# A change to a kernel

A Trainium2 kernel in raw Bass. Each change is traced through the code before it is run; then its result is given, and at the end why.

## The inputs

From the reference program:

~~~python
D_MODEL = 1024
BATCH = 1
SEQ = 128
DEPTH = 1
DEC_BATCH = 1
DEC_SEQ = 512
PAST_LEN = 256
GRID_W = 64
CONV_WIDTH = 512
CONV_K = 3
NA_HEADS = 8
NA_HEAD_DIM = 64
NA_WIDTH = NA_HEADS * NA_HEAD_DIM
WIN_H = 8
WIN_W = 16
COL_BLOCK = 16
COL_BAND = 32
PEER_HEADS = 8
PEER_KEY_DIM = 256
N_KEYS = 128
N_EXPERTS = N_KEYS * N_KEYS
PEER_TOPK = 16
PEER_BLOCK = 128
LN_EPS = 1e-5
NEG_INF = -1e30
ALPHA = (2 * DEPTH) ** 0.25
BETA = (8 * DEPTH) ** -0.25
IN_COLS = 3 * CONV_WIDTH + 3 * NA_WIDTH + 2 * D_MODEL
IN_SPLITS = (CONV_WIDTH, 2 * CONV_WIDTH, 3 * CONV_WIDTH,
             3 * CONV_WIDTH + NA_WIDTH, 3 * CONV_WIDTH + 2 * NA_WIDTH,
             3 * CONV_WIDTH + 3 * NA_WIDTH, 3 * CONV_WIDTH + 3 * NA_WIDTH + D_MODEL)
kernel_name = "hybrid_flow_shortconv_natten_peer_step"
_drawn_inputs = setup_inputs
def setup_inputs(seed: int = 0) -> dict:
    key = jax.random.key(seed)
    ks = jax.random.split(key, 24)
    def nrm(k, shape, s):
        return jax.random.normal(k, shape, jnp.float32) * s
    cache_shape = (DEC_BATCH, DEPTH, PAST_LEN, NA_HEADS, NA_HEAD_DIM)
    return {
        'x_prompt': nrm(ks[0], (BATCH, SEQ, D_MODEL), 1.0),
        'x_sample': nrm(ks[1], (DEC_BATCH, DEC_SEQ, D_MODEL), 1.0),
        'cache_k': nrm(ks[2], cache_shape, 1.0),
        'cache_v': nrm(ks[3], cache_shape, 1.0),
        'c': nrm(ks[4], (DEC_BATCH, D_MODEL), 1.0),
        'c_ctx': nrm(ks[5], (D_MODEL,), 1.0),
        'w_ada': nrm(ks[6], (DEPTH, D_MODEL, 6 * D_MODEL), 0.5 * D_MODEL ** -0.5),
        'b_ada': nrm(ks[7], (DEPTH, 6 * D_MODEL), 0.02),
        'w_in': nrm(ks[8], (DEPTH, D_MODEL, IN_COLS), D_MODEL ** -0.5),
        'conv_w': nrm(ks[9], (DEPTH, CONV_K, CONV_WIDTH), CONV_K ** -0.5),
        'w_conv_out': nrm(ks[10], (DEPTH, CONV_WIDTH, D_MODEL), CONV_WIDTH ** -0.5),
        'w_na_out': nrm(ks[11], (DEPTH, NA_WIDTH, D_MODEL), NA_WIDTH ** -0.5),
        'rpb': nrm(ks[12], (DEPTH, NA_HEADS, 2 * WIN_H - 1, 2 * WIN_W - 1), 0.1),
        'w_o': nrm(ks[13], (DEPTH, D_MODEL, D_MODEL), BETA * D_MODEL ** -0.5),
        'ln1_g': 1.0 + nrm(ks[14], (DEPTH, D_MODEL), 0.02),
        'ln1_b': nrm(ks[15], (DEPTH, D_MODEL), 0.02),
        'w_query': nrm(ks[16], (DEPTH, D_MODEL, PEER_HEADS * PEER_KEY_DIM), D_MODEL ** -0.5),
        'sub_keys': nrm(ks[17], (DEPTH, PEER_HEADS, 2, N_KEYS, PEER_KEY_DIM // 2), (PEER_KEY_DIM // 2) ** -0.5),
        'expert_u': nrm(ks[18], (DEPTH, N_EXPERTS, D_MODEL), D_MODEL ** -0.5),
        'expert_v': nrm(ks[19], (DEPTH, N_EXPERTS, D_MODEL), BETA),
        'ln2_g': 1.0 + nrm(ks[20], (DEPTH, D_MODEL), 0.02),
        'ln2_b': nrm(ks[21], (DEPTH, D_MODEL), 0.02),
    }
def setup_inputs(seed=0):
    import zlib
    import numpy as np
    out = dict(_drawn_inputs(seed))
    spreads = {}
    factors = {'cache_k': 7.762, 'cache_v': 6.773, 'rpb': 64.0, 'ln2_g': 8.702, 'ln2_b': 8.108}
    for name, (base, spread) in spreads.items():
        noise = np.random.default_rng([zlib.crc32(name.encode()), seed]).standard_normal(out[name].shape)
        drawn = base * np.exp(spread * noise) if base else spread * noise
        out[name] = __import__('jax').numpy.asarray(drawn.astype(out[name].dtype))
    for name, factor in factors.items():
        out[name] = (out[name] * factor).astype(out[name].dtype)
    return out
~~~

## The kernel

This version passes the check below. Parts that the changes do not touch are left out, as marked.

~~~python
from contextlib import ExitStack
import numpy as np
import concourse.bass as bass
from concourse import mybir
ALU = mybir.AluOpType
ACT = mybir.ActivationFunctionType
AX = mybir.AxisListType.X
F32 = mybir.dt.float32
U32 = mybir.dt.uint32
P = 128
D = 1024
KD = D // P
CTX, LAT = 128, 512
NT = CTX + LAT
TILES = NT // P
SECTIONS = ((0, CTX), (CTX, LAT))
GRID_W, ROWS = 64, 8
PAST = 256
HEADS, HD = 8, 64
WIN_W, COL_BLOCK, COL_BAND = 16, 16, 32
WIDE = COL_BLOCK + COL_BAND
BLOCKS = GRID_W // COL_BLOCK
RPB_H, RPB_W = 15, 31
PEER_HEADS, TOPK, NKEYS = 8, 16, 128
# ... lines 25 to 28 left out
GROUP = 8
# ... lines 30 to 35 left out
HALF = 512
MERGE = ("gconv", "gna", "branch")
# ... lines 38 to 41 left out
ORDER = (0, 1, 3, 4, 2)
TURN = {e: n for n, e in enumerate(ORDER)}
ENDING = (0, 1, 2, 3, 4)
DENSE = (3, 4)
GATHERED = 3
DTOK = len(DENSE) * P
KEYHALF = NKEYS // 2
STREAM = 2 * NKEYS
RING = 4
BATCH = 8
# ... lines 52 to 80 left out
PROJ = (0, 2, 1, 5, 3, 4)
ADA_AFTER = ((), (4,), (5,), (6,), (7,), ())
LATE_ADA, LAST_ADA = (8, 9), (10, 11)
WHOLE, CONV_IN = (5, 3, 4), (0, 2, 1)
PROJ_AT = tuple(range(6)) + tuple(6 + 4 * n for n in range(4))
PROJ_CTX, PROJ_QKV = 6, PROJ_AT[-1]
PIECE_AFTER = {0: 1, 1: 2, 2: 3, 4: 4, 5: 5, 6: 6, 8: 7, 9: 8, 10: 9, 12: 10, 13: 11}
CONV_AFTER = {2: 0, 6: 1, 10: 2, 14: 3}
# ... lines 89 to 94 stand in the diff
    out = [("ctx", b, 0, 0) for b in range(2)]
    out += [("lat", hp, j, par) for hp in range(HEADS // 2) for j in range(BLOCKS) for par in range(2)]
# ... lines 97 to 105 left out
def backbone(nc, x_prompt, x_sample, xT, ck_T, cache_v, c_T, w_ada, b_ada, w_in, convw_T, w_branch,
# ... lines 107 to 109 left out
    mods_d = nc.dram_tensor("mods_d", (2, 6 * D), F32, kind="Internal").ap()
    x1_d = nc.dram_tensor("x1_d", (NT, D), F32, kind="Internal").ap()
    u2_d = nc.dram_tensor("u2_d", (NT, D), F32, kind="Internal").ap()
    def rows(prompt, sample, e):
        return prompt[0] if e == 0 else sample[0, (e - 1) * P:e * P, :]
    with ExitStack() as ctx:
        def sem(name):
            return ctx.enter_context(nc.semaphore(name))
        arena = ctx.enter_context(nc.sbuf_tensor("arena", [P, 53184], F32))
        psum = ctx.enter_context(nc.psum_tensor("psum", [P, 8 * HALF], F32))
        def bank(b, n=1):
            return psum[:, b * HALF:(b + n) * HALF]
# ... lines 122 to 131 left out
        W, W_FLAT, W_PARTS = [[at(o, *shape) for o in W_AT] for shape in ((KD, HALF), (KD * HALF,), (4, KD * P))]
        UR = [at(12288 + 1024 * i, D) for i in range(GROUP)]
        UT = at(20480, KD, NT)
        Aq, Bk, Cy = at(25600, 4, NT), at(28160, 4, NT), at(30720, 4, NT)
        YNA = [at(33280, 4, CTX), at(33792, 4, LAT)]
        CT = at(33792, 4, CTX)
        VB = at(35840, 2 * BLOCKS, HALF)
        MODS = at(35840, 6 * D)[0:2, :]
        CK = at(39936, 4, PAST)
        CV = at(40960, 2, HALF)
        WB = at(41984, HEADS, ROWS, WIDE)
        SK = at(45056, 2 * PEER_HEADS, NKEYS)
        XC, CG = [[at(4096 * i + o, HALF) for i in range(2)] for o in (3072, 3584)]
        V = [at(17408, 1, HALF), at(33792, TILES - 1, HALF)]
        KTOK = at(17920, HALF)
        S = [[at(12288 + HALF * i, HALF) for i in range(2)], [at(8192 + HALF * i, HALF) for i in range(4)]]
        PT = [[at(13312 + HALF * i, HALF) for i in range(2)], [at(10240 + HALF * i, HALF) for i in range(4)]]
        PRM = [[at(12288 + 1024 * i, D) for i in range(5)],
               [at(35840 + 1024 * i, D) for i in range(5)]]
        XB = [at(17408, D), at(43008, D)]
# ... lines 152 to 154 left out
        H = at(25600, KEYHALF, DTOK)
        RINGS = [at(8192 + 1024 * i, D) for i in range(RING)]
        XR = [at(18432, D)] + [at(40960 + 1024 * (e % 2), D) for e in range(1, TILES)]
        U2 = [at(19456, D)] + [at(29696 + 1024 * (e % 2), D) for e in range(1, TILES)]
# ... lines 159 to 162 left out
        U2B = [at(47104, D), at(44032, D), at(47104, D)]
# ... lines 164 to 167 left out
        HOT_I = [at(8192, BATCH, NKEYS), UT[:, :, 4 * P:5 * P]]
# ... lines 169 to 180 left out
        LEFT = keep(HEADS, ROWS, COL_BAND)
        IDN = keep(P)
        IDXF = keep(2 * PEER_HEADS * TOPK)
        EID, GATE, DOTS = [keep(HK).bitcast(U32)], [keep(HK)], [keep(HK)]
        RIGHT_LOW = at(small[0], HEADS // 2, ROWS, COL_BAND)
# ... lines 186 to 190 left out
        MODT, CONVW, MASK, IOTA = keep(16, 2), keep(4, 3), keep(3, COL_BAND), keep(NKEYS)
# ... lines 192 to 202 left out
        UPPER_UT, UPPER_PARTS, PART = 32, 40, 3072
        PARTS_AT = 41984
# ... lines 205 to 212 left out
        def bias_of(h, j):
            if j == 0:
                own = LEFT[:, h, :, :]
            elif j < BLOCKS - 1:
                off = BAND_START[j] - j * COL_BLOCK + COL_BLOCK
                own = WB[:, h, :, off:off + COL_BAND]
            elif h < HEADS // 2:
                own = RIGHT_LOW[:, h, :, :]
# ... lines 221 to 223 left out
            return own.rearrange("p (a r) c -> p a r c", a=2)
        w_land = [sem(f"w_land{i}") for i in range(WSLOTS + 1)]
        part_land = [[sem(f"{kind}_land{c}") for c in range(4)] for kind in MERGE]
        consts_in, x_in, bias_in, ctx_in = sem("consts_in"), sem("x_in"), sem("bias_in"), sem("ctx_in")
        bada_in, keys_in = sem("bada_in"), sem("keys_in")
        cond_in, ada_out, ada_summed = sem("cond_in"), sem("ada_out"), sem("ada_summed")
        silu_step, ada_done, mod_added, modt_done, modt_ready = (
            sem("silu_step"), sem("ada_done"), sem("mod_added"), sem("modt_done"), sem("modt_ready"))
        u_ready, mods_out = sem("u_ready"), sem("mods_out")
        proj_done, proj_out, conv_step = sem("proj_done"), sem("proj_out"), sem("conv_step")
        kt_done, kt_out, cache_out, band_in = sem("kt_done"), sem("kt_out"), sem("cache_out"), sem("band_in")
        sc_done, s_scaled, win_step, max_done, exp_done = (
            sem("sc_done"), sem("s_scaled"), sem("win_step"), sem("max_done"), sem("exp_done"))
        bias_masked, prob_done = sem("bias_masked"), sem("prob_done")
        recip_done, norm_done, pt_done, pt_out, pv_done, po_out = (
            sem("recip_done"), sem("norm_done"), sem("pt_done"), sem("pt_out"), sem("pv_done"), sem("po_out"))
        gates_done, merge_done, sig_out, merge_step = (
            sem("gates_done"), sem("merge_done"), sem("sig_out"), sem("merge_step"))
        prm_in = [sem("prm_in0"), sem("prm_in1")]
        xb_in = sem("xb_in")
        store_out = [sem("store_out0"), sem("store_out1")]
        wo_done, ln_step, sqrt_done, ut_done, ut_out = (
# ... lines 246 to 252 stand in the diff
        gelu_done, weighed = sem("gelu_done"), sem("weighed")
        fin_step, fsqrt_done = sem("fin_step"), sem("fsqrt_done")
        y_out = sem("y_out")
        ctx_u2_in, late_u2_in = sem("ctx_u2_in"), sem("late_u2_in")
        ring_in, ring_out = [sem(f"ring_in{i}") for i in range(RING)], sem("ring_out")
        dgelu_out, spread_done, spread_out = sem("dgelu_out"), sem("spread_done"), sem("spread_out")
        hot_i, hot_j, dense_done = sem("hot_i"), sem("hot_j"), sem("dense_done")
        gated, placed = sem("gated"), sem("placed")
        product, ranks_set = sem("product"), sem("ranks_set")
        zero_set, rank_done, rank_out = sem("zero_set"), sem("rank_done"), sem("rank_out")
        cols_ready, summed = sem("cols_ready"), sem("summed")
        sum_land = u_land + [sem(f"sum_land{i}") for i in range(1, RING)]
        loads = weight_loads()
        slot_of, before, last, counts, landed = {}, {}, {}, [0] * (WSLOTS + 1), {}
# ... lines 267 to 276 left out
        def freed_by(key):
# ... lines 278 to 286 left out
            if kind == "out":
                return wo_done, 1 if key[1] == 0 else TILES
# ... lines 289 to 305 left out
        def pt_buf(n):
            return PT[0][n] if n < 2 else PT[1][n % 4]
# ... lines 308 to 315 stand in the diff
            for dst, src in zip(PRM2[s], (mods_d[s:s + 1, 5 * D:6 * D], ln2_g[0:1, :], ln2_b[0:1, :])):
                eng.dma_start(dst, src.partition_broadcast(P)).then_inc(prm2_in, 16)
# ... lines 318 to 321 left out
        def landings():
# ... lines 323 to 325 left out
            fetched += [("sum", 1, q, sum_slot(q)) for q in range(ROUND * GATE_ROUNDS)]
            fetched += [("score", 2, k, k % GROUP) for k in range(first, HK)]
            fetched += [("sum", 1, q, sum_slot(q)) for q in range(ROUND * GATE_ROUNDS, HK)]
# ... lines 329 to 338 left out
        def _(sp):
            sp.wait_ge(cond_in, 48)
            for key in loads:
                if key == ("conv", 1, 1):
                    sp.wait_ge(proj_out, PROJ_AT[6 + 1])
                    sp.wait_ge(mods_out, 32)
# ... lines 345 to 353 left out
                dst, done = W_FLAT[slot_of[key]], w_land[slot_of[key]]
                if key[0] in MERGE and key[2] == 1:
                    if key[0] == "gconv":
                        for c in range(4):
                            sp.wait_ge(gates_done, 8 * key[1] + c + 1)
                            part = slice(c * KD * P, (c + 1) * KD * P)
                            for i, block in ((0, 6), (1, 8)):
                                own = W_PARTS[slot_of[MERGE[i], key[1], 1]]
                                sp.dma_start(own[:, c, :], w_in[block + 1, :, part]).then_inc(part_land[i][c], 16)
                            sp.wait_ge(merge_done, 8 * key[1] + c + 1)
                            own = W_PARTS[slot_of["branch", key[1], 1]]
                            sp.dma_start(own[:, c, :], w_branch[1, :, part]).then_inc(part_land[2][c], 16)
                    continue
                if before[key]:
                    sp.wait_ge(*freed_by(before[key]))
                kind = key[0]
                if kind == "ada":
                    sp.dma_start(dst, w_ada[key[1]]).then_inc(done, 16)
                elif kind == "in":
                    sp.dma_start(dst, w_in[key[2]]).then_inc(done, 16)
                elif kind == "conv":
                    part = slice(key[2] * KD * P, (key[2] + 1) * KD * P)
                    for i, block in enumerate(CONV_IN):
                        sp.dma_start(W_PARTS[slot_of[key]][:, i, :], w_in[block, :, part]).then_inc(done, 16)
                elif kind in ("gconv", "gna"):
                    i = MERGE.index(kind)
                    if key[1] == 0:
                        sp.dma_start(dst, w_in[6 + 2 * i]).then_inc(done, 16)
                    else:
                        early = slice(0, 3 * KD * P)
                        sp.dma_start(dst[:, early], w_in[6 + 2 * i, :, early]).then_inc(done, 16)
                        sp.wait_ge(conv_step, 14 + CONV_OPS * (3 + i))
                        sp.dma_start(dst[:, 3 * KD * P:], w_in[6 + 2 * i, :, 3 * KD * P:]).then_inc(part_land[i][3], 16)
                elif kind == "branch":
                    sp.dma_start(dst, w_branch[key[2]]).then_inc(done, 16)
                elif kind == "out":
                    sp.dma_start(dst, w_o[key[2]]).then_inc(done, 16)
                else:
                    sp.dma_start(dst, w_query[key[2]]).then_inc(done, 16)
# ... lines 393 to 401 stand in the diff
                    sp.wait_ge(q_done, 4 * TILES)
                    all_stored(sp)
                if n == 2 * RING:
                    sp.wait_ge(mods_out, 32)
                    load_x1(sp, 0)
                    load_norm(sp, 0)
                if n == STORE_AT:
                    store_y(0)
                if n == NKEYS:
                    sp.wait_ge(placed, BATCHES)
                if n == NKEYS + 1:
                    sp.wait_ge(summed, GATE_ROUNDS)
                if n >= RING:
                    sp.wait_ge(ring_out, n - RING + 1)
# ... lines 416 to 419 left out
                sp.dma_start(RINGS[n % RING], src).then_inc(ring_in[n % RING], 16)
            for e in ENDING[1:]:
                store_y(e)
            sp.wait_ge(y_out, 16 * TILES)
            sp.wait_ge(cache_out, 32)
        @block.gpsimd
        def _(pool):
            pool.dma_start(MODS, b_ada[0:1, :].partition_broadcast(2)).then_inc(bada_in, 16)
            pool.wait_ge(cond_in, 48)
            for k in range(KD):
                pool.dma_start(UT[:, k, :], xT[k * P:(k + 1) * P, :]).then_inc(x_in, 16)
# ... lines 431 to 437 left out
            def mask_bias(out, h0, h1, j):
                off = BAND_START[j] - j * COL_BLOCK + COL_BLOCK
                mask = MASK[:, MASK_OF[j]:MASK_OF[j] + 1, :].unsqueeze(1).to_broadcast([P, h1 - h0, ROWS, COL_BAND])
                pool.tensor_tensor(out, WB[:, h0:h1, :, off:off + COL_BAND], mask, ALU.add).then_inc(bias_masked, 1)
            pool.wait_ge(kt_out, 1)
            pool.dma_start(new_k[0, 0].rearrange("t h d -> t (h d)"), KTOK).then_inc(cache_out, 16)
# ... lines 444 to 449 stand in the diff
                pool.indirect_dma_start(slot, None, table[0], bass.IndirectOffsetOnAxis(ap=number, axis=0)).then_inc(land, 16)
            def fetch(table, numbers, slots, lands, b0):
# ... lines 452 to 491 left out
            def last_values():
                pool.wait_ge(summed, ROUNDS)
                for k in range(BESIDE, HK):
                    pool.wait_ge(v_free, HK + k - 7)
                    pool.wait_ge(ring_out, NKEYS + 1 + PACED_FROM + PACE * (k - BESIDE) // (HK - BESIDE))
                    if k // GROUP % 2 == 0:
# ... lines 498 to 505 stand in the diff
                    fetch_row(expert_v, EID[0][:, k:k + 1], UR[k % GROUP], v_land[k % GROUP])
                pool.wait_ge(v_free, HK + GROUP)
# ... lines 508 to 512 left out
            pool.wait_ge(mod_added, mod_adds(11))
            pool.dma_start(mods_d[:, 5 * D:6 * D], MODS[:, 5 * D:6 * D]).then_inc(mods_out, 16)
# ... lines 515 to 522 left out
            for i, half in enumerate(RIGHT_HIGH):
                h0 = HEADS // 2 + 2 * i
                for h in (h0, h0 + 1):
                    raw = WB[:, h, :, 0:COL_BAND].rearrange("p (a r) c -> p a r c", a=2)
                    mask = MASK[:, 2:3, :].unsqueeze(1).to_broadcast([P, 2, ROWS // 2, COL_BAND])
                    pool.tensor_tensor(bias_of(h, BLOCKS - 1), raw, mask, ALU.add).then_inc(bias_masked, 1)
# ... lines 529 to 532 left out
            pool.wait_ge(store_out[0], 32)
            pool.dma_start(U2B[0], u2_d[0:P, :]).then_inc(ctx_u2_in, 16)
# ... lines 535 to 537 left out
                fetch_row(expert_u, EID[0][:, k:k + 1], UR[k % GROUP], u_land[k % GROUP])
            first_values()
# ... lines 540 to 545 stand in the diff
            for k in range(GROUP * SCORED_GROUPS, GROUP * SCORED_GROUPS + GROUP):
                pool.wait_ge(summed, LAST_SUM[k % GROUP] + 1)
# ... lines 548 to 552 left out
        def _(pe):
            def ada(g):
                w = weights(pe, ("ada", g))
                if g >= LATE_ADA[0] + 2:
                    pe.wait_ge(mod_added, mod_adds(g - 2))
# ... lines 558 to 564 left out
            def ada_sum(g):
                pe.wait_ge(ada_out, g + 1)
                if g >= 2:
                    pe.wait_ge(mod_added, mod_adds(g - 2))
                pe.matmul(sum_bank(g)[0:2, :], SEL, PARTS4[g % 2], start=True, stop=True).then_inc(ada_summed, 1)
            def project(s, n):
# ... lines 571 to 575 left out
                if s == 0:
# ... lines 577 to 579 left out
                    for c in range(1 if values else 4):
                        for k in range(KD):
# ... lines 582 to 585 left out
                            else:
                                own = w[:, k, c, :] if g in CONV_IN else w[:, k, c * P:(c + 1) * P]
# ... lines 588 to 602 left out
            def project_piece(m):
                c, i = divmod(m, len(CONV_IN))
                weights(pe, ("conv", 1, c))
                own = W_PARTS[slot_of["conv", 1, c]][:, i, :].rearrange("p (k n) -> p k n", n=P)
# ... lines 607 to 785 left out
            def value_half(n, d):
                own = H[:, n, d * P:(d + 1) * P] if n < KEYHALF else upper(n - KEYHALF, 1)[:, d, :]
# ... lines 788 to 798 left out
            def section(s):
                t0, n_tok = SECTIONS[s]
                tok = slice(t0, t0 + n_tok)
                for hf in range(2):
                    for c in range(4):
# ... lines 804 to 807 left out
                        for k in range(KD):
                            pe.matmul(bank(0)[:, 0:n_tok], wc[:, k, :], UT[:, k, tok], start=k == 0, stop=k == KD - 1)
                        wn = merge_weights(pe, "gna", s, hf, c)
                        for k in range(KD):
                            mm = pe.matmul(bank(1)[:, 0:n_tok], wn[:, k, :], UT[:, k, tok], start=k == 0,
                                           stop=k == KD - 1)
                        mm.then_inc(gates_done, 1)
                        if d >= 1:
                            pe.wait_ge(merge_step, 2 * d - 1)
# ... lines 817 to 821 left out
                        for k in range(4):
                            mm = pe.matmul(bank(3)[:, 0:n_tok], wb[:, 4 + k, :], YNA[s][:, k, :], start=k == 0,
# ... lines 824 to 842 stand in the diff
                            mm = pe.matmul(bank(2 * (e % 2) + hf), MT[s][:, k, loc], w[:, k, :], start=k == 0,
                                           stop=k == KD - 1)
                    mm.then_inc(wo_done, 1)
                    if e > tiles[0]:
                        turn_u2(e - 1)
                if s == 0:
                    for g in LAST_ADA:
                        ada(g)
                    turn_u2(0)
# ... lines 852 to 858 stand in the diff
                    if i >= 2:
                        if i >= 6:
# ... lines 861 to 867 left out
                for i in range(4 * tiles[0], 4 * tiles[-1] + 4):
                    e, qg = ORDER[i // 4], i % 4
                    w = weights(pe, ("query", s, qg))
                    pe.wait_ge(ut_out, e + 1)
                    if i >= 2:
                        pe.wait_ge(q_out, i - 1)
                    for c in range(4):
                        for k in range(KD):
                            mm = pe.matmul(bank(i % 2)[:, c * P:(c + 1) * P], w[:, k, c * P:(c + 1) * P],
                                           UT[:, k, e * P:(e + 1) * P], start=k == 0, stop=k == KD - 1)
                    mm.then_inc(q_done, 1)
                    if i == 4:
                        turn_u2(tiles[-1])
                    if i > 4 * tiles[0]:
                        key_scores(i - 1)
                key_scores(4 * tiles[-1] + 3)
# ... lines 884 to 907 left out
        def _(act):
# ... lines 909 to 919 left out
            for i in range(PROJ_CTX):
# ... lines 921 to 926 left out
                if PROJ[i] == 5:
                    dst, src = V[0][:, 0, :], bank(i % 2)
                else:
                    dst = {0: Aq, 2: Bk, 1: Cy, 3: Aq, 4: Bk}[PROJ[i]][:, :, 0:CTX]
                    src = bank(i % 2).rearrange("p (c t) -> p c t", t=P)
                act.activation(dst, src, ACT.Copy).then_inc(proj_out, 1)
            def take_projection():
                for i in range(PROJ_CTX, PROJ_QKV):
# ... lines 935 to 937 left out
                    if WHOLE[n] == 5:
                        dst = V[1][:, c, :]
                    else:
                        dst = {3: Aq, 4: Bk}[WHOLE[n]][:, c, CTX:NT]
                    if WHOLE[n] == 3:
                        dst = dst.rearrange("p (j r c) -> p r j c", j=BLOCKS, r=ROWS)
# ... lines 944 to 947 left out
            def take_piece(m):
# ... lines 949 to 952 left out
                dst = (XC[c % 2], CG[c % 2], Cy[:, c, CTX:NT])[i]
# ... lines 954 to 956 left out
            def scale(n):
# ... lines 958 to 960 left out
                if UNITS[n][0] == "ctx":
                    dst, src = s_buf(n), bank(n)
                else:
                    dst, src = s_buf(n)[:, PAST:HALF], unit_bank(6, n)
# ... lines 965 to 977 left out
            def take_out(n):
# ... lines 979 to 983 left out
                if kind == "ctx":
                    own = slice(HD * a, HD * a + HD)
                    act.activation(YNA[0][own], src[own].rearrange("p (a b) -> p a b", a=4),
                                   ACT.Copy).then_inc(po_out, 1)
                else:
                    dst = YNA[1][:, a, :].rearrange("p (r c) -> p r c", c=GRID_W)[:, :, j * COL_BLOCK:(j + 1) * COL_BLOCK]
# ... lines 990 to 1023 left out
            def normalise(n):
                act.wait_ge(recip_done, n + 1)
                act.activation(s_buf(n), s_buf(n), ACT.Copy, scale=RINV[:, n % 3, 0:1]).then_inc(prob_done, 1)
# ... lines 1027 to 1029 left out
            def load_x(e):
                act.dma_start(XB[min(e, 1)], rows(x_prompt, x_sample, e)).then_inc(xb_in, 16)
            def section(s):
# ... lines 1033 to 1037 left out
                own = mods_d[s:s + 1, :]
                for n, row in ((0, own[:, 2 * D:3 * D]), (1, ln1_g[0:1, :]), (2, ln1_b[0:1, :]),
                               (3, own[:, 4 * D:5 * D]), (4, own[:, 3 * D:4 * D])):
                    act.dma_start(PRM[s][n], row.partition_broadcast(P)).then_inc(prm_in[s], 16)
                for i in range(8):
                    d = 8 * s + i
                    act.wait_ge(gates_done, d + 1)
                    if d >= 1:
                        act.wait_ge(merge_step, 2 * d)
                    src = bank(0, 2).rearrange("p (a b) -> p a b", a=2)[:, :, 0:n_tok]
                    act.activation(SG[s], src, ACT.Sigmoid).then_inc(sig_out, 1)
                    if s == 1 and i == WEIGH_STEP:
                        weigh(0)
                if s == 0:
                    act.wait_ge(cache_out, 32)
# ... lines 1053 to 1059 stand in the diff
                    if s == 0:
# ... lines 1061 to 1078 stand in the diff
                    if i >= 2:
                        act.wait_ge(ss_done, i - 1)
                    act.activation(QT[s][i % 2], bank(i % 2).rearrange("p (c t) -> p c t", t=P), ACT.Copy
# ... lines 1082 to 1085 left out
                keep_scores(4 * tiles[-1] + 3)
# ... lines 1087 to 1089 left out
            def expert_gelu(m):
                act.wait_ge(ring_out, 2 * m + 2)
                if m in FREED_BY_RANK:
                    act.wait_ge(topk_step, 80 * (TURN[FREED_BY_RANK[m]] + 1))
# ... lines 1094 to 1100 stand in the diff
                if m == (KEYHALF + UPPER_PARTS) // 2:
                    act.wait_ge(pick_step, PICKED[2])
                if m < KEYHALF // 2:
                    dst, src = H[:, 2 * m:2 * m + 2, :], bank(m % 4).rearrange("p (a b) -> p a b", a=2)
                else:
                    dst, src = upper(2 * m - KEYHALF, 2), bank(m % 4).rearrange("p (a b) -> p a b", a=4)
                act.activation(dst, src, ACT.Gelu).then_inc(dgelu_out, 1)
            def gate_hot(i):
                d, t0 = divmod(i * BATCH, P)
                act.wait_ge(hot_i, i + 1)
                for t in range(BATCH):
                    own = HOT_I[i % 2][:, t, :]
                    act.activation(own, own, ACT.Copy, scale=SPREAD[DENSE[d]][:, 2, t0 + t:t0 + t + 1]
                                   ).then_inc(gated, 1)
            def take_numbers():
                act.wait_ge(rank_done, 1)
                act.activation(by_round(BY_PICK[0]), by_quad(bank(5)[:, 0:P]), ACT.Copy).then_inc(rank_out, 1)
            def take_weights():
                act.wait_ge(rank_done, 2)
                act.activation(by_round(BY_PICK[1]), by_quad(bank(4)[:, 0:P]), ACT.Copy).then_inc(rank_out, 1)
# ... lines 1121 to 1124 left out
            def take_spread(e):
                d = DENSE.index(e)
                act.wait_ge(spread_done, d + 1)
                act.activation(SPREAD[e], bank(5 - d)[:, 0:3 * P].rearrange("p (a b) -> p a b", a=3), ACT.Copy
# ... lines 1129 to 1159 left out
        def _(dve):
# ... lines 1161 to 1178 left out
            def add_mods(g):
                dve.wait_ge(ada_summed, g + 1)
                own = MODS[:, g * HALF:(g + 1) * HALF]
# ... lines 1182 to 1196 left out
            def convolve():
                own = slice(0, CTX)
# ... lines 1199 to 1215 left out
            def convolve_piece(c):
                base, h, ct, bg = 14 + CONV_OPS * c, XC[c % 2], CG[c % 2], Cy[:, c, CTX:NT]
# ... lines 1218 to 1262 left out
            def score(e, lo, hi):
                for k in range(lo, hi):
                    b = k % GROUP
                    dve.wait_ge(u_land[b], LANDED["score", e, k])
                    dve.tensor_tensor_reduce(UR[b], UR[b], U2B[e], 1.0, 0.0, ALU.mult, ALU.add,
                                             DOTS[e % 2][:, k:k + 1]).then_inc(u_free, 1)
            def context_attention():
# ... lines 1270 to 1275 left out
                dve.wait_ge(mod_added, mod_adds(9))
                dve.tensor_scalar(MODS[:, 4 * D:5 * D], MODS[:, 4 * D:5 * D], 1.0, None, ALU.add).then_inc(mod_added, 1)
# ... lines 1278 to 1290 left out
            def route(e, part):
                base = PICKED[e] - PICKS_OF[e]
                val = VAL.rearrange("p (h s k) -> p h s k", s=2, k=TOPK)
                numbered = NUMBERED.rearrange("p (h s k) -> p h s k", s=2, k=TOPK)
                cube = [P, PEER_HEADS, TOPK, TOPK]
                if part == 0:
# ... lines 1297 to 1307 stand in the diff
                if part or e:
                    dve.wait_ge(pick_step, base + ROUTE_AT[part])
                step = [base + ROUTE_AT[part]]
# ... lines 1311 to 1319 left out
                digits = DIGITS[e] if e in DENSE else (AF, BF)
                gate = DGATE[e] if e in DENSE else GATE[e % 2]
# ... lines 1322 to 1372 left out
                else:
                    if e == 1:
                        done(dve.scalar_tensor_tensor(PICKS, AF, float(NKEYS), BF, ALU.mult, ALU.add))
                        settle()
                        done(dve.tensor_copy(EID[1], PICKS))
                    elif e not in DENSE:
                        done(dve.scalar_tensor_tensor(EID[e % 2], AF, float(NKEYS), BF, ALU.mult, ALU.add))
                    dve.wait_ge(gexp_done, TURN[e] + 1)
                    done(dve.tensor_reduce(GSUM, smax, AX, ALU.add))
# ... lines 1382 to 1384 left out
                    done(dve.tensor_tensor(gate.rearrange("p (h k) -> p h k", k=TOPK), smax,
                                           GSUM.unsqueeze(2).to_broadcast([P, PEER_HEADS, TOPK]), ALU.mult))
                assert step[0] == base + (ROUTE_AT[part + 1] if part < PARTS - 1 else PICKS_OF[e]), (part, step[0] - base)
            def section(s):
                n_tok = SECTIONS[s][1]
                tiles = (0,) if s == 0 else (1, 2, 3, 4)
                for i in range(8):
# ... lines 1392 to 1395 left out
                    dve.tensor_tensor(sg, sg, bank(2, 2).rearrange("p (a b) -> p a b", a=2)[:, :, 0:n_tok],
                                      ALU.mult).then_inc(merge_step, 1)
                    dve.wait_ge(merge_step, 2 * d + 1)
# ... lines 1399 to 1422 stand in the diff
                    for g in LAST_ADA:
                        add_mods(g)
            def rank_keys(e, qg):
                si = 4 * TURN[e] + qg
# ... lines 1427 to 1450 left out
            def begin_finish(e):
                prm, base, x1 = PRM2[min(e, 1)], FIN * e, X1B[e]
                y = {0: YS, 1: YS, 2: YS_LATE, 3: bank(2, 2), 4: bank(4, 2)}[e]
                if e in DENSE:
                    dve.wait_ge(dense_done, DENSE.index(e) + 1)
# ... lines 1456 to 1516 left out
            def hot(i):
# ... lines 1518 to 1525 left out
                for dst, keys, done in ((HOT_I, keys_i, hot_i), (HOT_J, keys_j, hot_j)):
                    dve.tensor_tensor(dst[i % 2], keys.to_broadcast(full), IOTA.unsqueeze(1).to_broadcast(full),
                                      ALU.is_equal).then_inc(done, 1)
            def gate_products(i):
# ... lines 1530 to 1533 left out
                own = H[:, :, cols]
                dve.tensor_tensor(own, src[:, 0:KEYHALF, :], own, ALU.mult)
                own = at(0, UPPER_UT, DTOK)[:, :, cols]
                dve.tensor_tensor(own, src[:, KEYHALF:KEYHALF + UPPER_UT, :], own, ALU.mult)
                own = UT[:, d:KD:2, 0:2 * P].rearrange("p q (c t) -> p c q t", c=2)[:, :, :, t0:t0 + BATCH]
                gate = src[:, KEYHALF + UPPER_UT:KEYHALF + UPPER_PARTS, :].rearrange("p (c q) t -> p c q t", c=2)
                dve.tensor_tensor(own, gate, own, ALU.mult)
                own = at(PARTS_AT, 3, PART)[:, :, 0:8 * DTOK].rearrange("p a (q t) -> p a q t", q=8)[:, :, :, cols]
                gate = src[:, KEYHALF + UPPER_PARTS:NKEYS, :].rearrange("p (a q) t -> p a q t", a=3)
                dve.tensor_tensor(own, gate, own, ALU.mult).then_inc(product, 1)
# ... lines 1544 to 1553 left out
            dve.wait_ge(ctx_u2_in, 16)
            context_rows(FIRST_ROWS)
# ... lines 1556 to 1562 stand in the diff
                    + [(rank_keys, 4, qg) for qg in range(4)] + [(route, 4, part) for part in range(PARTS)]
                    + [(rank_keys, 2, qg) for qg in range(4)] + [(route, 2, part) for part in range(PARTS)]):
# ... lines 1565 to 1573 left out
            dve.wait_ge(q_done, 4 * TILES)
# ... lines 1575 to 1587 left out
LNS = 11
FIN = 9
# ... lines 1590 to 1592 left out
PICKS_OF = [ROUTE_AT[-1] + {1: 1, 3: -1, 4: -1}.get(e, 0) for e in range(TILES)]
PICKED = {e: sum(PICKS_OF[a] for a in ORDER[:n + 1]) for n, e in enumerate(ORDER)}
# ... lines 1595 to 1607 left out
PACE = NKEYS - RING - 2 - PACED_FROM
assert (HK - BESIDE) % (2 * GROUP) == 0 and BESIDE % (2 * GROUP) == 0 and GATE_ROUNDS % 4 == 0
# ... lines 1610 to 1619 stand in the diff
def bias_at():
    p, h, i, w = np.ogrid[0:P, 0:HEADS, 0:ROWS, 0:WIDE]
    r, q = p // COL_BLOCK, p % COL_BLOCK
    return 15 - q + h * RPB_H * RPB_W + (ROWS - 1 - r + i) * RPB_W + w
def kernel(**inputs):
# ... lines 1625 to 1631 left out
    def tiles(w, parted=()):
# ... lines 1633 to 1636 left out
    laid = {
# ... lines 1638 to 1640 left out
        "w_ada": tiles(i["w_ada"][0]), "b_ada": i["b_ada"], "w_in": tiles(i["w_in"][0], (0, 1, 2, 6, 7, 8, 9)),
        "convw_T": i["conv_w"][0].reshape(3, 4, P).transpose(2, 1, 0),
        "w_branch": tiles(_np.concatenate([i["w_conv_out"][0], i["w_na_out"][0]], axis=0), (0, 1)),
        "bias_rows": rpb[bias_at()],
        "w_o": tiles(i["w_o"][0]), "ln1_g": i["ln1_g"], "ln1_b": i["ln1_b"], "w_query": tiles(i["w_query"][0]),
        "sub_keys_T": i["sub_keys"][0].reshape(2 * PEER_HEADS, NKEYS, P).transpose(2, 0, 1),
        "expert_u": i["expert_u"], "expert_v": i["expert_v"], "ln2_g": i["ln2_g"], "ln2_b": i["ln2_b"],
        "expert_uT": i["expert_u"][0].reshape(NKEYS, NKEYS, KD, P).transpose(0, 3, 2, 1).reshape(NKEYS, P, D),
# ... lines 1649 to 1663 left out
~~~

## The check

Each version is built for the chip and then run in the instruction-level simulator with its race detector on. The run must end, and the outputs must be finite and agree with the reference within bounds. A version can fail by a data race, a semaphore race, a deadlock, NaN or inf, wrong values, a read of memory that it has not written, or a refusal by the build. The simulator fills memory that was never written with NaN and refuses most reads of bytes that still belong to an earlier tile. The race detector takes semaphore waits and drains, with what follows from them, as order. Queue order serves between TensorE's matmuls and transposes, except in the row-tile case below; on another engine it does not order a compute instruction's write after an earlier compute instruction's read, whatever the distance. It also counts as data races, when nothing orders them, two engines on one PSUM bank and 32-partition quadrant, reads included; two matmuls from different row tiles of one tiling mode into one bank and quadrant; and two Pool instructions in which different Q7 cores both read or both write the same 16 partitions, the cores being counted from each operand's start partition. A wait on an engine's compute instruction covers its earlier compute instructions. Most reads of SBUF or PSUM bytes last written under another tensor's name are refused, padding included.

## Change 1, to the kernel above

~~~diff
--- before.py
+++ after.py
@@ -89,6 +89,8 @@
 CONV_OPS = 5
 ADA_AT = {0: (), 1: (8, 9), 2: (), 3: (), 4: ()}
 SUMS_AT = {0: (), 1: (), 2: (8, 9), 3: (), 4: ()}
+def ln_base(e):
+    return LNS * e if e < 2 else LNS + (LNS - 2) * (e - 1)
 def mod_adds(g):
     return g + 1 if g < 4 else g + 2 if g < 10 else g + 3
 def units():
@@ -246,7 +248,8 @@
             sem("wo_done"), sem("ln_step"), sem("sqrt_done"), sem("ut_done"), sem("ut_out"))
         q_done, q_out, ss_done, ss_out, topk_step, pick_step, gexp_done = (
             sem("q_done"), sem("q_out"), sem("ss_done"), sem("ss_out"), sem("topk_step"), sem("pick_step"), sem("gexp_done"))
-        x1_in, u2_in = [sem(f"x1_in{e}") for e in range(TILES)], sem("u2_in")
+        x1_in = [sem(f"x1_in{e}") for e in range(TILES)]
+        u2_part, u2_made, u2_stored = sem("u2_part"), sem("u2_made"), sem("u2_stored")
         prm2_in, u_land, v_land = sem("prm2_in"), [sem(f"u_land{i}") for i in range(GROUP)], [
             sem(f"v_land{i}") for i in range(GROUP)]
         u_free, v_free = sem("u_free"), sem("v_free")
@@ -308,8 +311,8 @@
         def unit_bank(b, n):
             return bank(b + n % 2)[:, 0:PAST]
         def all_stored(eng):
-            eng.wait_ge(store_out[0], 80)
-            eng.wait_ge(store_out[1], 48)
+            eng.wait_ge(store_out[0], 64)
+            eng.wait_ge(store_out[1], 32)
         def load_x1(eng, e):
             eng.dma_start(X1B[e], x1_d[e * P:(e + 1) * P, :]).then_inc(x1_in[e], 16)
         def load_norm(eng, s):
@@ -393,9 +396,6 @@
             def store_y(e):
                 sp.wait_ge(fin_step, FIN * (e + 1))
                 sp.dma_start(rows(y_prompt, y_sample, e), X1B[e]).then_inc(y_out, 16)
-            sp.wait_ge(store_out[1], 32)
-            sp.wait_ge(merge_step, 32)
-            sp.dma_start(U2B[1], u2_d[P:2 * P, :]).then_inc(u2_in, 16)
             sp.wait_ge(q_done, 4 * TILES - 3)
             for n in range(STREAM):
                 if n == RING:
@@ -444,6 +444,7 @@
             pool.wait_ge(mod_added, mod_adds(9) + 1)
             pool.dma_start(mods_d[:, 0:5 * D], MODS[:, 0:5 * D]).then_inc(mods_out, 16)
             pool.wait_ge(mods_out, 16)
+            pool.wait_ge(modt_done, 2)
             for c in range(4):
                 pool.dma_start(CK[:, c, :], ck_T[c * P:(c + 1) * P, :]).then_inc(ctx_in, 16)
             def fetch_row(table, number, slot, land):
@@ -498,8 +499,21 @@
                         fetch_row(expert_v, EID[0][:, k:k + 1], UR[k % GROUP], u_land[k % GROUP])
                     else:
                         fetch_row(expert_v, EID[0][:, k:k + 1], VR[2][k % GROUP], v_land[k % GROUP])
+            def second_input(e):
+                pool.wait_ge(ln_step, ln_base(e + 1))
+                pool.wait_ge(prm_in[1], 80)
+                dst = U2B[1] if e == 1 else U2[e]
+                pool.tensor_tensor(dst, XR[e], PRM[1][3], ALU.mult).then_inc(u2_part, 1)
+                pool.wait_ge(u2_part, e)
+                pool.tensor_tensor(dst, dst, PRM[1][4], ALU.add).then_inc(u2_made, 1)
             def first_values():
                 for k in range(HK):
+                    for e in (1, 2):
+                        if k == VALUES_IN_MERGE + NORM_ROWS * (e - 1) + GROUP:
+                            second_input(e)
+                    if k == VALUES_IN_MERGE + 2 * NORM_ROWS + GROUP:
+                        pool.wait_ge(u2_made, 2)
+                        pool.dma_start(u2_d[2 * P:3 * P, :], U2[2]).then_inc(u2_stored, 16)
                     if k < GROUP:
                         pool.wait_ge(u_free, HK + k + 1)
                     pool.wait_ge(v_free, k + 1)
@@ -540,6 +554,7 @@
             routed(1)
             score_rows(1, 0, HK)
             routed(2)
+            pool.wait_ge(u2_stored, 16)
             pool.dma_start(U2B[2], u2_d[2 * P:3 * P, :]).then_inc(late_u2_in, 16)
             score_rows(2, 0, GROUP * SCORED_GROUPS)
             gate_rounds()
@@ -824,19 +839,25 @@
                                            stop=k == 3)
                         mm.then_inc(merge_done, 1)
                 pe.wait_ge(merge_step, 16 * (s + 1))
+                if s == 0:
+                    pe.wait_ge(mod_added, mod_adds(9) + 1)
+                    for m in range(16):
+                        mm = pe.transpose(bank(5)[:, 2 * m:2 * m + 2], MODS[:, 3 * D + m * P:3 * D + (m + 1) * P], IDN[0:2, 0:2])
+                    mm.then_inc(modt_done, 1)
                 tiles = (0,) if s == 0 else (1, 2, 3, 4)
                 def turn_u2(e):
-                    pe.wait_ge(ln_step, LNS * (e + 1))
+                    pe.wait_ge(ln_step, ln_base(e + 1))
                     if e >= 1:
                         pe.wait_ge(ut_out, e)
+                    own = XR[e] if e else U2[e]
                     for k in range(KD):
                         mm = pe.transpose(bank(4, 2)[:, k * P:(k + 1) * P],
-                                          U2[e][:, k * P:(k + 1) * P], IDN)
+                                          own[:, k * P:(k + 1) * P], IDN)
                     mm.then_inc(ut_done, 1)
                 for e in tiles:
                     loc = slice((e - tiles[0]) * P, (e - tiles[0] + 1) * P)
                     if e >= 3:
-                        pe.wait_ge(ln_step, LNS * (e - 2) + 1)
+                        pe.wait_ge(ln_step, ln_base(e - 2) + 1)
                     for hf in range(2):
                         w = weights(pe, ("out", s, hf))
                         for k in range(KD):
@@ -852,7 +873,7 @@
                     for g in LAST_ADA:
                         ada_sum(g)
                 else:
-                    pe.wait_ge(ln_step, LNS * tiles[-1] + 1)
+                    pe.wait_ge(ln_step, ln_base(tiles[-1]) + 1)
                 pe.wait_ge(keys_in, 16)
                 def key_scores(i):
                     pe.wait_ge(q_out, i + 1)
@@ -1053,7 +1074,7 @@
                 load_x(s)
                 tiles = (0,) if s == 0 else (1, 2, 3, 4)
                 for e in tiles:
-                    act.wait_ge(ln_step, LNS * e + 6)
+                    act.wait_ge(ln_step, ln_base(e) + 6)
                     act.activation(RSTD[:, 0:1], MV[:, 1:2], ACT.Sqrt).then_inc(sqrt_done, 1)
                     if e + 1 in tiles:
                         load_x(e + 1)
@@ -1061,18 +1082,27 @@
                         for g in LAST_ADA:
                             take_partial(g)
                     act.wait_ge(ut_done, e + 1)
-                    act.activation(UT[:, :, e * P:(e + 1) * P], bank(4, 2).rearrange("p (k t) -> p k t", t=P),
-                                   ACT.Copy).then_inc(ut_out, 1)
-                    act.wait_ge(ln_step, LNS * (e + 1))
+                    if e:
+                        act.wait_ge(modt_ready, 2)
+                        for k in range(KD):
+                            mm = act.activation(UT[:, k, e * P:(e + 1) * P], bank(4, 2)[:, k * P:(k + 1) * P], ACT.Identity,
+                                                scale=MODT[:, KD + k, s:s + 1], bias=MODT[:, k, s:s + 1])
+                        mm.then_inc(ut_out, 1)
+                    else:
+                        act.activation(UT[:, :, e * P:(e + 1) * P], bank(4, 2).rearrange("p (k t) -> p k t", t=P),
+                                       ACT.Copy).then_inc(ut_out, 1)
+                    act.wait_ge(ln_step, ln_base(e + 1))
                     act.dma_start(x1_d[e * P:(e + 1) * P, :], XR[e]).then_inc(store_out[e % 2], 16)
-                    if e not in DENSE:
+                    if e == 0:
                         act.dma_start(u2_d[e * P:(e + 1) * P, :], U2[e]).then_inc(store_out[e % 2], 16)
                 def keep_scores(i):
                     if i >= 4:
                         e = ORDER[i // 4]
                         act.wait_ge(ss_done, i + 1)
+                        if i == 4 * TURN[4]:
+                            act.wait_ge(u2_made, 2)
                         if i == 4 * TURN[2]:
-                            act.wait_ge(store_out[0], 80)
+                            act.wait_ge(store_out[0], 64)
                         act.activation(LATE[e][:, i % 4, :], bank(2 + i % 2), ACT.Copy).then_inc(ss_out, 1)
                 for i in range(4 * tiles[0], 4 * tiles[-1] + 4):
                     act.wait_ge(q_done, i + 1)
@@ -1094,7 +1124,7 @@
                 if m == FREED_BY_ROUTE:
                     act.wait_ge(pick_step, PICKED[1])
                 if m == FREED_BY_STORE:
-                    act.wait_ge(store_out[1], 48)
+                    act.wait_ge(store_out[1], 32)
                 if m == KEYHALF // 2:
                     act.wait_ge(y_out, 16)
                     act.wait_ge(q_done, 4 * TILES)
@@ -1297,11 +1327,12 @@
                     dve.wait_ge(ranks_set, 1)
                     dve.wait_ge(topk_step, 80 * (TURN[e] + 1))
                 if part == 0 and e == 1:
-                    dve.wait_ge(store_out[1], 48)
+                    dve.wait_ge(store_out[1], 32)
+                    dve.wait_ge(ut_done, 4)
                 if part == PARTS - 1 and e == 2:
                     dve.wait_ge(rank_done, 1)
                 if part == 3 and e == 1:
-                    dve.wait_ge(store_out[0], 64)
+                    dve.wait_ge(u2_stored, 16)
                     dve.wait_ge(ut_done, TILES)
                 if part == 3 and e == 3:
                     dve.wait_ge(ss_done, 4 * TILES)
@@ -1399,24 +1430,30 @@
                     dve.tensor_tensor(MT[s][:, i, :], sg[:, 0, :], sg[:, 1, :], ALU.add).then_inc(merge_step, 1)
                     if s == 1:
                         context_rows(MERGE_ROWS[i])
+                if s == 0:
+                    dve.wait_ge(modt_done, 2)
+                    dve.tensor_copy(MODT, bank(5)[:, 0:32].rearrange("p (a b) -> p a b", b=2)).then_inc(modt_ready, 1)
                 for e in tiles:
-                    base = LNS * e
-                    xr, xb, u2 = XR[e], XB[s], U2[e]
+                    base = ln_base(e)
+                    xr, xb = XR[e], XB[s]
                     dve.wait_ge(wo_done, e + 1)
                     dve.wait_ge(prm_in[s], 80)
                     dve.wait_ge(xb_in, 16 * (e + 1))
                     if e >= 3:
-                        dve.wait_ge(store_out[e % 2], 32 * (e // 2))
+                        dve.wait_ge(store_out[e % 2], 16 if e == 3 else 48)
+                        dve.wait_ge(u2_made, e - 2)
                     dve.tensor_tensor(xr, bank(2 * (e % 2), 2), PRM[s][0], ALU.mult).then_inc(ln_step, 1)
                     dve.wait_ge(ln_step, base + 1)
                     dve.scalar_tensor_tensor(xr, xb, ALPHA, xr, ALU.mult, ALU.add).then_inc(ln_step, 1)
                     dve.wait_ge(ln_step, base + 2)
                     statistics(ln_step, base + 2, xr)
                     normed(ln_step, base + 2, xr, PRM[s][1], PRM[s][2], sqrt_done, e + 1)
-                    dve.wait_ge(ln_step, base + 9)
-                    dve.tensor_tensor(u2, xr, PRM[s][3], ALU.mult).then_inc(ln_step, 1)
-                    dve.wait_ge(ln_step, base + 10)
-                    dve.tensor_tensor(u2, u2, PRM[s][4], ALU.add).then_inc(ln_step, 1)
+                    if e == 0:
+                        u2 = U2[0]
+                        dve.wait_ge(ln_step, base + 9)
+                        dve.tensor_tensor(u2, xr, PRM[s][3], ALU.mult).then_inc(ln_step, 1)
+                        dve.wait_ge(ln_step, base + 10)
+                        dve.tensor_tensor(u2, u2, PRM[s][4], ALU.add).then_inc(ln_step, 1)
                     if s == 1:
                         context_rows(NORM_ROWS)
                 if s == 0:
@@ -1556,7 +1593,7 @@
             latent_attention()
             section(1)
             choose(1)
-            dve.wait_ge(u2_in, 16)
+            dve.wait_ge(u2_made, 1)
             k = 0
             for n, (do, e, part) in enumerate(
                     [(rank_keys, 3, qg) for qg in range(4)] + [(route, 3, part) for part in range(PARTS)]
@@ -1610,10 +1647,11 @@
 FIRST_ROWS = 30
 PAIR_ROWS = (6, 6, 4, 2, 6, 6, 4, 2, 6, 6, 4, 2, 6, 6, 2, 2)
 BEFORE_MERGE = 17
-MERGE_ROWS, NORM_ROWS = (11, 13, 13, 13, 14, 14, 12, 2), 4
+MERGE_ROWS, NORM_ROWS = (11, 13, 13, 13, 14, 14, 12, 2), 5
 WEIGH_STEP = 0
-CHOICE_ROWS = (4, 3, 3, 3, 3, 3, 3, 3, 3, 3)
+CHOICE_ROWS = (3, 3, 3, 3, 3, 3, 3, 2, 2, 2)
 assert sum(MERGE_ROWS[:WEIGH_STEP + 1]) + BEFORE_MERGE + FIRST_ROWS + sum(PAIR_ROWS) == HK and len(CHOICE_ROWS) == 4 + PARTS
+VALUES_IN_MERGE = sum(MERGE_ROWS[WEIGH_STEP + 1:])
 assert sum(MERGE_ROWS[WEIGH_STEP + 1:]) + 4 * NORM_ROWS + sum(CHOICE_ROWS) == HK
 _OUTS = [((1, CTX, D), "y_prompt"), ((1, LAT, D), "y_sample"), ((1, 1, CTX, HEADS, HD), "new_k"),
          ((1, 1, CTX, HEADS, HD), "new_v")]
~~~

### Trace

1. The hunks in order.
 - `ln_base(e)`: 0, 11, then 11+9(e-1): ln_base(2)=20, (3)=29, (4)=38, (5)=47.
 - `u2_in` goes; `u2_part`, `u2_made`, `u2_stored` arrive.
 - `all_stored` drops to 64 and 32.
 - SP loses the U2B[1] load and its waits on `store_out[1]` and `merge_step`.
 - Pool waits `modt_done` 2 before the CK loads, gains `second_input(1)`, `second_input(2)`, and a store of U2[2] to u2_d; it waits `u2_stored` before loading U2B[2].
 - PE transposes MODS into bank 5 in section 0; `turn_u2` reads XR for e>=1.
 - ACT scales and biases from MODT into UT for e>=1; only tile 0 stores u2; `keep_scores` waits change.
 - DVE waits change, MODT is copied from bank 5, the u2 arithmetic stays only for e=0.
 - Row constants change and `VALUES_IN_MERGE` is added.

2. Row counts. MERGE_ROWS sums to 11+13+13+13+14+14+12+2=92; without the first, 81, so VALUES_IN_MERGE=81. 4·NORM_ROWS=20. CHOICE_ROWS is 7·3+3·2=27. 81+20+27=128=HK. The length is 10, as before. First assertion: 11+17+30+70 (pairs: 18+18+18+16)=128. Both assertions hold.

3. ln_step counts. Tile 0 makes 11 increments. Tiles 1 to 4 make 9: product, sum, seven in `statistics` and `normed` (the old code waited base+9 before u2, so nine precede it). The end of tile e is ln_base(e+1): 11, 20, 29, 38, 47. `ln_base(e)+6` for Sqrt matches the old LNS*e+6. For e=1 the function gives LNS·1=11, and the e<2 branch agrees with the other formula (11+9·0). `turn_u2`, PE's `ln_base(e-2)+1` and `ln_base(4)+1`=39 follow. Are there other LNS uses unprinted? `LNS` readers in left-out lines cannot be seen; every printed one is changed.

4. store_out counts. Old: [0] tile 0 x1,u2 (32), tile 2 x1,u2 (64), tile 4 x1 (80). New: tile 0 32, tile 2 x1 48, tile 4 x1 64. [1]: tile 1 x1 16, tile 3 x1 32. `all_stored` 64/32 matches. DVE e=3 reuses XR[3], the same slot as XR[1] (40960+1024·(e%2)): it waits store_out[1]>=16, right. e=4 reuses XR[2]'s: store_out[0]>=48, right. Pool's `store_out[0], 32` is tile 0's pair and stays; tile 2's x1 could not fill it early. A count of 32 could be met by partial completions of three DMAs: tile 2's x1 is much later, and issued only after other waits; the old code had the same overlap in kind. `all_stored` style sums are full sums. The DVE wait 48 is the full sum of the three. The wait 16 for store_out[1] has tile 3's x1 after it, which depends on ln_base(4), which follows this wait. Closed.

5. XR[3] overwritten: other readers of XR[1]? PE `turn_u2(1)` reads XR[1]; previously it read U2. DVE at e=3 writes XR[3] after `wo_done` 4. PE: after tile e's matmuls and `wo_done`, `turn_u2(e-1)` runs. For e=2, wo_done 3, then turn_u2(1); then e=3's matmuls, wo_done 4. A wait on PE's matmul covers its earlier ones, so turn_u2(1) is done at wo_done 4. For e=4: XR[2] was read by turn_u2(2), after e=3's matmuls and before wo_done 5. Covered. Pool's `second_input(1)` reads XR[1]: DVE waits u2_made >= e-2 = 1 for e=3, 2 for e=4. Closed by that line. XR[0] at 18432 is not read by turn_u2, since `own = XR[e] if e else U2[e]`.

6. Deadlock of that wait. Does Pool reach second_input(1) before DVE tile 3? It sits in first_values at k=81+5·0+8=89. By there Pool has issued k 0..88, each waiting `v_free, k+1`, that is up to v_free 89; and u_free HK+1..HK+8 for k<8. What frees v: DVE context_rows (value phase). WEIGH_STEP=0, so values begin after the first merge step: 81 rows in merge steps 1..7, then 5 after each tile. Row counters then reach 81 at the end of merge, 86 after tile 1, 91 after tile 2. Before k=89 is handled, k=88 needs v_free 89 if the iteration body waits it. What does `v_free, k+1` mean? Iteration k fetches into a slot whose earlier row must have been consumed.

7. The meaning of v_free. `last_values` waits `v_free, HK + k - 7` for row k of the second table: row k, ring of 8, needs k-8+1 = k-7 rows consumed in tile 1's sequence, offset HK. So context values consumed give v_free up to HK, and `v_free, k+1` in first_values means context row k consumed. `pool.wait_ge(v_free, HK + GROUP)` also fits. The fetch in first_values then is of tile-1's or the next rows into slot freed by context row k? The name says the loop has HK trips; the fetched content at left-out lines is unseen. For k<GROUP `u_free HK+k+1` is also waited: context score rows have used the slots. So is the loop fetching context value k: waiting v_free k+1 with k=0 would need the first value already consumed, impossible for its own fetch. Thus the lines left out between hold a different index, or v_free is incremented ahead by other work (for instance ACT or DVE priming). The line `if k < GROUP: wait u_free HK+k+1` means UR slots for the first 8 rows freed by scoring; `v_free, k+1` for row k+8's slot freed would be a pair within one trip.

8. Two readings. (a) v_free k+1 gates the fetch of row k itself, with v_free counting e.g. rows weighed (two steps) such that it is met without row k. (b) it counts consumption and the trip issues something into that slot. In last_values, row k waits HK+k-7: with v_free incremented once per consumed row, context consumption gives 128, tile... With 1 extra per row from a different consumer the offset would not read that way. In (b), trips fetch into slots freed by value row k; those fetches are score rows of a later tile (`score_rows(1,...)` follows, though) or values k+8. The offset +GROUP in the diff, `VALUES_IN_MERGE + NORM_ROWS*(e-1) + GROUP`, suits trip k waiting on consumption of k-8, so that trip 89 follows trip 88, which needs 81 consumed rows. Tile e=1's five rows come after its LN. Under (b) trip 88 needs v_free 89 with 91 available after tile 2, before tile 3. DVE's tile 3 wait comes after 91 rows. So even under (b) trip 88 passes (89<=91), and second_input(1) runs. For e=2: trip 94; needs trip 93's v_free 94, available after tile 3's rows (96), before tile 4's wait. So no cycle on either reading: under (b) tile 4 waits u2_made 2 with 96 rows consumed. Under a reading with k-7, it is earlier still.

9. Do those rows themselves need fetches from beyond? On reading (a) at trip 89, second_input(1) waits ln_base(2)=20, DVE's tile 1, which needs rows 0..80 fetched (done: 89 rows issued). Tile 1's rows 81..85 are issued. Tile 2's rows 86..90: 89, 90 come after second_input(1), which needs only tile 1. Trip 94 needs ln 29 (tile 2 norm), preceded by rows ≤85: fetched. Store at k=81+10+8=99: waits u2_made 2, Pool's own. `u2_part, e` counts 1, 2. No cycle.

10. second_input's memory. dst U2B[1] at 44032..45055 (1024 columns): writer formerly SP's DMA after `merge_step 32` and store_out. Who else uses 44032? WB is 41984+8·8·48=3072 → 45056; it covers U2B[1]; XB[1] is at 43008..44031, adjacent. Merge step 32 finished is implied by ln_step 20, after section(1) merge. WB readers are DVE latent attention, before. PE weights MERGE at W slots elsewhere. PRM[1] at 35840+5·1024=40960; indices 3, 4 are 38912..40959. VB 35840.. and CK 39936 are overlaid; the ACT DMAs with prm_in[1] 80 close the read. XR[1] at 41984, XR[2] at 40960. U2[2] at 29696, U2[1] at 30720: dst for e=2 is U2[2], 29696..30719, inside Bk (28160..30719). Bk's readers are attention, done before merge; the old DVE wrote U2[2] there at the same phase. Is MT elsewhere? Left out, but U2's placement beside MT was in use by e=2 earlier in time. H overlaps U2[2]: H is 25600..41983, and `keep_scores` waits u2_made 2 at i=4·TURN[4]=12. H writes by expert_gelu come later, after q_done. But the store DMA of U2[2] into u2_d reads 29696..30719 until u2_stored 16. LATE[4] written by ACT at i=12 waits only u2_made 2, not u2_stored; LATE[2] at i=16 waits store_out[0] 64 instead of 80, where before 64 covered u2 tile 2's store.

11. Does LATE[4] or LATE[2] cover 29696? Old: keep_scores at 12 (tile 4) had no wait for tile 2's u2 store, and `store_out[0],80` at 16 (tile 2) covered x1 of tiles 2, 4 and the u2 store. The new wait u2_made 2 suggests LATE[4] overlies PRM[1], XR or U2B reads by Pool. LATE[2] at i=16 needs XR[2]/XR[4] at 40960 or U2[2]. LATE's definition is left out. H overwrites at 29696: m for H[:,2m]: (29696-25600)/256=16, so m=8 writes U2[2]; guards: FREED_BY_STORE, store_out[1] 32, and rank waits are printed; is u2_stored covered? DVE route part 3 e=1 waits `u2_stored, 16` where it earlier waited store_out[0] 64, meaning route e=1's part 3 writes over U2[2]; ACT's m == FREED_BY_ROUTE waits pick_step PICKED[1], which follows. That closes H. DVE's route part 0 e=1 waits store_out[1] 32 and `ut_done 4`: x1 tile 3's source and XR[3]'s turn. So route(1) scratch overlies XR[3] and U2[2].

12. Route(1) runs where? choose(1) right after section(1), with context rows interleaved. CHOICE_ROWS: 4 rank parts + route parts. Part 3 is reached after CHOICE rows 0..7, 23 rows: v consumption at 101+23=124. Pool's store trip 99 is then reached. Deadlock none, on either reading.

13. XR[4] (40960) and XR[3] (41984): turn_u2(4) reads XR[4] after query i==4 in section 1: ut_done 5. Who overwrites XR[4] before? DVE's `ut_done TILES` at part 3 stands. LATE at ACT: i=12 q_done 13 follows turn_u2(4) on PE. PE parts use 41984 later.

14. MODT path. PE transposes `MODS[:, 3D+mP ...]`, [2,128] into bank 5 [128,2], identity IDN[0:2,0:2]. MODS at base partition 0. mod_adds(9)+1 = 12: the +1 on columns 4D..5D is DVE's. MODT[:, m] with m 0..7 from 3D (shift) and 8..15 from 4D (1+scale). ACT uses scale MODT[:, KD+k, 1], bias MODT[:, k, 1]; section s row 1. Correct: old u2 = xr·PRM3(4D)+PRM4(3D). ACT.Identity with per-partition pointers fits UT's feature-major layout, since bank(4,2) block k holds features by token.

15. MODT old contents. MODT was used for the first modulation (modt_done, modt_ready 1), read by DVE or others producing u in UT. Overwriting on DVE waits modt_done 2; readers of the old MODT (u_ready, both sections) finished before projections; PE's merge matmuls of section 0 waited on UT. Latent columns of UT were produced before latent projections; is that before section(0) merge? PROJ_CTX pieces come with projection; `u_ready` gating is left out. PE bank 5: who uses it then? merge uses banks 0..3, and section 0's turn_u2(0) writes bank(4,2), ordered behind on PE, but DVE reads bank 5 in the copy (modt_ready 2).

16. Does turn_u2(0) on PE wait for DVE's copy? It waits ln_step 11, DVE instructions after the copy in the same queue. Waiting on DVE's later instruction covers the earlier copy. Bank 5's earlier readers, such as ada sum_bank and ACT evacuations in context attention, precede the merges: merge_step 16 is on DVE. po_out on ACT precedes YNA use in merge. LAST_ADA's ada(10) uses come after wo_done. Closed on printed lines. Start-flag concern: transposes overwrite, and no group is open.

17. MODS lives at 35840..41983, and CK (39936) and CV (40960) overlap columns 4096..; 4D..5D is 4096..5120, CK at offset 4096: hence Pool's new `modt_done 2` before CK. Cycle: PE's modt_done 2 comes after section 0's merge and merge_step 16, needing context attention only (ck cache is latent). Context K cached output `kt_out` waits precede. Pool's mods_d store 0:5D earlier. But bank 5D:6D at 40960 is CV, loaded elsewhere. VB at 35840..39935 overlaps 3D..4D (38912..39935): VB's writers? VB is built for latent attention bands, after; ("band_in"). If by DMA from V[1], which ACT takes from projection 5 with latent, its order against the MODS reads is in left-out code. V[1] lies at 33792..35839. VB DMAs need mods_out presumably, not modt_done.

18. SP's `("conv",1,1)` branch waits proj_out PROJ_AT[7] and mods_out 32, then left-out lines issue band loads: VB after all twelve ada sections stored (mods_out 32 needs mod_adds(11), which comes after section 0's LAST_ADA). ada(10) on PE follows the transposes; add_mods on DVE waits ada_summed, a later PE instruction. So the VB load is ordered after the transposes transitively. Closed. But Pool's order: CK wait modt_done precedes the 5D:6D store; PE reaches it without CK. No cycle.

19. second_input on Pool: each core's partitions read and write natively, same-partition operands; u2_part wait closes the RAW. DMA of U2[2] waits u2_made 2. DVE `score(1)` waits u2_made 1 in place of u2_in: U2B[1] ready. `late_u2_in` load after u2_stored. U2B[2] at 47104 shares U2B[0]; unchanged. GpSimd touches no PSUM.

20. The freed U2B[1] write earlier than old: XB[1] at 43008..44031 does not meet 44032. SK at 45056 neither. WB's bias reads are DVE latent attention, finished before ln_step 20. Pool's own mask reads of WB precede, at bias_masked, consumed by DVE. Prior writer DMA bias_in also consumed. Good. UT writes for e: previously same places; PE's merge reads of UT are done by wo_done.

21. Forecast: no fault found on printed lines. The riskiest access is Pool's read of XR[1]/XR[2] against DVE's reuse, closed by `dve.wait_ge(u2_made, e - 2)`; the residue is LATE's unseen placement and u2_stored. A pass is forecast.

Verdict before the run: it passes the check (chance of passing: 72 in 100).

### Result

The version passed the check. It also gave the right result on a Trainium2 chip.

## Why change 1 passed

A near version failed with a data race:

~~~text
RaceCondition: Single-core race (core 0)
READ(arena) without proper synchronization with prior op WRITE(arena) that updates ctx_in to 16, but this READ only waited on ctx_in >= 0. The prior op is SDMA packets on SWDGE queue 0 (qPoolDynamic) engines 0,1,2,3,4,5,6,7,8,9,10,11,12,13,14,15 (#17 on engine 0).
Prior Instruction I-778 :  PL DMACopy wait:S[mods_out]>=16 out=[dt.float32@arena_set+39936:[[53184, 128], [1, 256]]] in=[dt.float32@in_ck_T_dram_set:[[256, 128], [1, 256]]] queue=qPoolDynamic mode=Copy oob_is_err=True cce_op=AluOpType.bypass single_packet=False ant_dge_precooked=False  update:S[ctx_in]+=16
[cut]
~~~

From that version to this one:

~~~diff
--- before.py
+++ after.py
@@ -445,4 +445,5 @@
             pool.dma_start(mods_d[:, 0:5 * D], MODS[:, 0:5 * D]).then_inc(mods_out, 16)
             pool.wait_ge(mods_out, 16)
+            pool.wait_ge(modt_done, 2)
             for c in range(4):
                 pool.dma_start(CK[:, c, :], ck_T[c * P:(c + 1) * P, :]).then_inc(ctx_in, 16)
~~~

The place that could most easily have broken is the memory shared by `MODS` and `CK`. `MODS = at(35840, 6 * D)` keeps columns 4D to 5D at 39936 to 40959, and `CK = at(39936, 4, PAST)` occupies those same 1024 columns.

Before the change, `pool.wait_ge(mods_out, 16)` was enough: the read that had to end before the `CK` loads was the `mods_d` store of columns 0 to 5D. The change adds a later reader: in section 0 PE transposes sixteen blocks of `MODS[:, 3 * D + m * P:3 * D + (m + 1) * P]`. Block m=8 starts at 39936.

The near version lacks only `pool.wait_ge(modt_done, 2)`. Its message names the Pool copy I-778 with `wait:S[mods_out]>=16`, writing 256 columns at 39936, and a READ that waited only on `ctx_in` >= 0. The reader's id is cut; likely it is transpose m=8 or m=9. That read would take cache keys as scales.

The rule is in the message and the check: a DMA's write and an engine's read of the same bytes need semaphore waits or drains, with what follows from them, between them. `modt_done` is incremented on the last transpose, and a wait on it covers the earlier ones. The wait makes no cycle in the printed code, since PE reaches the transposes after the context merge, which needs no `CK`.

The trace in hindsight. The forecast was right. Step 17 decided it: it places CK over MODS column 4096, names "Pool's new `modt_done 2` before CK", and checks for a cycle. The near run confirms that hazard. Step 21 ranked another access, XR against DVE's reuse, as the riskiest.

Step 7 is false against the printed lines. The line after `pool.wait_ge(v_free, k + 1)` is `fetch_row(expert_v, EID[0][:, k:k + 1], UR[k % GROUP], v_land[k % GROUP])`, so the fetch is not left out, and trip k fetches context value row k. The closing `pool.wait_ge(v_free, HK + GROUP)` fits a count that runs `GROUP` ahead of the rows consumed, not one that ends at HK, and `last_values` alternates `UR` and `VR[2]`, sixteen slots, not a ring of 8. Step 8's reading (b), fetches of a later tile's score rows, falls with it; its remark that trip k waits on row k-8 fits.

Steps 7 to 9 guessed at what `v_free` counts; the pass settles that Pool and DVE do not deadlock there. Step 11 rested on the left-out `LATE` and `FREED_BY_ROUTE`, step 15 on left-out `u_ready` gating, and step 18 on left-out band loads; the pass shows no race the detector saw in them. Step 4 leaned partly on the old code for partial DMA completions.

To carry over. When a change adds a later reader of a buffer whose columns are reused by another load, find every load that overwrites those columns and check that its wait covers the new reader, not only the old one.
